# A change to a kernel

A Trainium2 kernel in raw Bass for eight cores. Each change is traced through the code before it is run; then its result is given, and at the end why.

## The inputs

From the reference program:

~~~python
D_MODEL = 1024
BATCH = 8
SEQ = 2048
DEPTH = 1
MEM_LEN = 256
ATT_HEADS = 8
ATT_KV_HEADS = 2
ATT_HEAD_DIM = 64
ATT_WIDTH = ATT_HEADS * ATT_HEAD_DIM
ATT_KV_WIDTH = ATT_KV_HEADS * ATT_HEAD_DIM
WINDOW = 128
ATT_BLOCK = 128
ROPE_THETA = 500000.0
ROPE_DIM = ATT_HEAD_DIM // 4
HG_HEADS = 4
HG_DIM = 128
HG_WIDTH = HG_HEADS * HG_DIM
HG_CHUNK = 64
MIX_WIDTH = ATT_WIDTH + HG_WIDTH
IN_COLS = ATT_WIDTH + 2 * ATT_KV_WIDTH + 4 * HG_WIDTH
X_HEADS = 4
X_HEAD_DIM = D_MODEL // X_HEADS
FFN_HIDDEN = -(-8 * D_MODEL // (3 * 256)) * 256
RMS_EPS = 1e-6
def setup_inputs(seed: int = 0) -> dict:
    key = jax.random.key(seed)
    ks = jax.random.split(key, 20)
    f32 = jnp.float32
    def w(k, shape, fan_in):
        return jax.random.normal(k, shape, f32) * (fan_in ** -0.5)
    def gain(k, shape):
        return 1.0 + 0.02 * jax.random.normal(k, shape, f32)
    x = jax.random.normal(ks[0], (BATCH, SEQ, D_MODEL), f32)
    mem = jax.random.normal(ks[1], (BATCH, MEM_LEN, D_MODEL), f32)
    offset = jax.random.randint(ks[2], (BATCH, 1), 0, 4096, dtype=jnp.int32)
    positions = offset + jnp.arange(SEQ, dtype=jnp.int32)[None, :]
    return {
        'x': x,
        'mem': mem,
        'positions': positions,
        'norm_mix': gain(ks[3], (DEPTH, D_MODEL)),
        'w_in': w(ks[4], (DEPTH, D_MODEL, IN_COLS), D_MODEL),
        'att_sinks': 0.5 * jax.random.normal(ks[5], (DEPTH, ATT_HEADS), f32),
        'att_out_gain': gain(ks[6], (DEPTH, ATT_WIDTH)),
        'hg_lb_logits': 0.5 * jax.random.normal(ks[7], (DEPTH + 1, HG_WIDTH), f32),
        'hg_out_gain': gain(ks[8], (DEPTH, HG_WIDTH)),
        'w_out': w(ks[9], (DEPTH, MIX_WIDTH, D_MODEL), MIX_WIDTH),
        'norm_xattn': gain(ks[10], (DEPTH, D_MODEL)),
        'norm_mem': gain(ks[11], (DEPTH, D_MODEL)),
        'w_xq': w(ks[12], (DEPTH, D_MODEL, D_MODEL), D_MODEL),
        'w_xkv': w(ks[13], (DEPTH, D_MODEL, 2 * D_MODEL), D_MODEL),
        'w_xo': w(ks[14], (DEPTH, D_MODEL, D_MODEL), D_MODEL),
        'norm_ffn': gain(ks[15], (DEPTH, D_MODEL)),
        'w_gate_up': w(ks[16], (DEPTH, D_MODEL, 2 * FFN_HIDDEN), D_MODEL),
        'w_down': w(ks[17], (DEPTH, FFN_HIDDEN, D_MODEL), FFN_HIDDEN),
        'norm_final': gain(ks[18], (D_MODEL,)),
    }
~~~

## The kernel

This version passes the check below. Parts that the changes do not touch are left out, as marked.

~~~python
import numpy as np
import concourse.bass as bass
import concourse.mybir as mybir
from concourse.bass_utils import run_bass_kernel_spmd
F32 = mybir.dt.float32
BF16 = mybir.dt.bfloat16
I32 = mybir.dt.int32
AF = mybir.ActivationFunctionType
ALU = mybir.AluOpType
S = 2048
DM = 1024
G = 512
# ... lines 13 to 51 left out
    def tick(self, key=None):
        self.n += 1
        if key is not None:
            self.log[key] = self.n
        return self.sem, self.step
    def at(self, key):
        return self.sem, self.log.get(key, 0) * self.step
# ... lines 59 to 62 left out
        self.before = None
# ... lines 64 to 67 left out
    def take(self, key, after=None):
        after, self.before = after or self.before, key
# ... lines 70 to 72 left out
    def back(self, key, tally):
        self.log["back", key] = (tally.name, tally.n)
# ... lines 75 to 88 left out
def _alloc(nc):
    M = Mem()
    M.xT = nc.dram_tensor("xT", [DM, S], F32, kind="ExternalInput").ap()
    M.memT = nc.dram_tensor("memT", [DM, MEM], F32, kind="ExternalInput").ap()
    M.pos = nc.dram_tensor("pos", [128, S], I32, kind="ExternalInput").ap()
    M.wu = nc.dram_tensor("wu", [NU, 128, 1024], F32, kind="ExternalInput").ap()
    M.prm = nc.dram_tensor("prm", [128, NPRM], F32, kind="ExternalInput").ap()
    M.cst = nc.dram_tensor("cst", [128, 6 * 128], F32, kind="ExternalInput").ap()
    M.yT = nc.dram_tensor("yT", [DM, S], F32, kind="ExternalOutput").ap()
    M.kvs = nc.dram_tensor("kvs", [128, 16 * MEM], BF16).ap()
    M.yv = M.yT.rearrange("(c p) t -> p c t", p=128)
    M.xv = M.xT.rearrange("(c p) t -> p c t", p=128)
    M.mv = M.memT.rearrange("(c p) t -> p c t", p=128)
    base = (nc.sbuf_base + 63) // 64 * 64
    def at(name, off, shape, dt):
        return nc.alloc_sbuf_tensor_at(name, shape, dt, offset=base + off)
# ... lines 105 to 115 left out
    M.X = [at("X%d" % g, O_X + 16384 * g, [128, 8, G], F32) for g in range(NGRP)]
    M.W = at("W", O_W, [128, NSLOT, 1024], BF16)
    M.H1 = [at("H1%d" % i, O_H1 + 8192 * i, [128, 8, G], BF16) for i in range(2)]
    M.ATT = [at("ATT%d" % i, O_MIX + 4096 * i, [128, 4, G], BF16) for i in range(2)]
    M.REC = [at("REC%d" % i, O_MIX + 8192 + 4096 * i, [128, 4, G], BF16) for i in range(2)]
    M.QA = at("QA", O_QKV, [128, 4, G], BF16)
    M.KA = at("KA", O_QKV + 4096, [128, 2, G], BF16)
    M.VA = at("VA", O_QKV + 6144, [128, 8, 128], BF16)
    new = run(O_X + 3 * 16384, O_W)
    M.COS = new("COS", [128, G], F32)
    M.SIN = new("SIN", [128, G], F32)
    M.T1 = new("T1", [128, G], F32)
    M.T2 = new("T2", [128, G], F32)
    M.PT = [new("PT%d" % i, [128, G], BF16) for i in range(4)]
    M.E = [new("E%d" % i, [128, G], BF16) for i in range(2)]
    M.QC = [new("QC%d" % i, [128, G], BF16) for i in range(2)]
    new = run(O_HG, nc.sbuf_usable_end - base)
    M.TH = [new("TH%d" % i, [128, G], F32) for i in range(2)]
    M.SQ = [new("SQ%d" % i, [128, G], F32) for i in range(2)]
    M.LG = [new("LG%d" % i, [128, G], F32) for i in range(2)]
    M.EN = [new("EN%d" % i, [128, G], F32) for i in range(2)]
    M.RO = [new("RO%d" % i, [128, G], F32) for i in range(2)]
    M.SG = [new("SG%d" % i, [128, G], F32) for i in range(2)]
    M.VR = [new("VR%d" % i, [128, G], BF16) for i in range(2)]
    M.QT = [new("QT%d" % i, [128, G], BF16) for i in range(2)]
    M.KT = [new("KT%d" % i, [128, G], BF16) for i in range(2)]
    M.KD = [new("KD%d" % i, [128, G], BF16) for i in range(2)]
    M.ST = [new("ST%d" % i, [128, 128], F32) for i in range(4)]
    M.SC = [new("SC%d" % i, [128, 128], F32) for i in range(4)]
    M.SGB = [new("SGB%d" % i, [128, 7, 128], BF16) for i in range(2)]
    M.SGC = [new("SGC%d" % i, [128, 128], BF16) for i in range(4)]
    M.AT = [new("AT%d" % i, [128, 2, G], F32) for i in range(2)]
    M.RA = new("RA", [128, 256], F32)
    assert 2 * O_HTF == 2 * O_HG + 32768
    new = run(O_TAIL, nc.sbuf_usable_end - base)
    M.DEN = new("DEN", [128, G], F32)
    M.NQ = [new("NQ%d" % i, [128, G], BF16) for i in range(2)]
    M.NR = new("NR", [128, G], F32)
    M.CB = new("CB", [128, 6, 128], BF16)
    M.PRM = new("PRM", [128, NPRM], F32)
    M.RST = new("RST", [128, G], BF16)
    M.LBT = new("LBT", [128, 20], F32)
    M.ES = new("ES", [128, 4], F32)
    M.EB = new("EB", [128, 4], F32)
    M.AQ = at("AQ", O_HG + 7 * 2048, [128, 2, G], BF16)
    M.MEMX = at("MEMX", O_X, [128, 8, MEM], F32)
    M.KV = at("KV", O_X, [128, 16, MEM], BF16)
    M.MN = at("MN", O_X + 8192, [128, 8, MEM], BF16)
    M.MQ = at("MQ", O_X + 12288, [128, 8, MEM], BF16)
    M.XVT = at("XVT", O_MIX, [128, 8, MEM], BF16)
    M.XW = at("XW", O_QKV, [128, 2, 1024], BF16)
    M.XE = [[at("XE%d%d" % (i, k), O_QKV + 4096 + 2048 * i + 1024 * k, [128, G], BF16) for k in range(2)] for i in range(2)]
    M.XO = [at("XO%d" % i, O_HG + 8192 * i, [128, 8, G], BF16) for i in range(2)]
    M.HTF = [at("HTF%d" % g, O_HTF + 8192 * g, [128, 8, G], BF16) for g in range(NGRP)]
    M.HID = at("HID", O_H1, [128, 8, S], BF16)
    M.GS = [at("GS%d" % i, O_QKV + 4096 + 2048 * i, [128, G], F32) for i in range(2)]
    M.NQ += [at("NQ%d" % (2 + i), O_TAIL - 2048 + 1024 * i, [128, G], BF16) for i in range(2)]
    M.NQ += [at("NQ%d" % (4 + i), O_QKV + 1024 * i, [128, G], BF16) for i in range(4)]
    M.FQ = [at("FQ%d" % c, O_HTF + 1024 * c, [128, G], BF16) for c in range(8)]
    M.PS = [nc.alloc_psum_tensor("PS%d" % i, [128, G], F32) for i in range(8)]
    M.PST = M.PS[4][:, :].bitcast(BF16)
    M.IDENT = M.CB[:, 0, :]
    M.ONES = M.CB[:, 1, :]
    M.PSW = M.CB[:, 2, :]
    M.MCUR = M.CB[:, 3, :]
    M.MPREV = M.CB[:, 4, :]
    M.MBLK = M.CB[:, 5, :]
# ... lines 183 to 206 left out
    q = [(x, g + 1) for x in QKV]
    return v + q[0:3] + [None] + q[3:7]
def works(hi, s):
    work = slots(hi)[s]
    return work if isinstance(work, list) else [work] if work else []
def ring_units(hi):
    lst = []
    for s in range(10):
        for work in works(hi, s):
            if work[0] == "kv":
                lst += [("kv", 2 * work[1] + k) for k in range(2)]
            elif work[0] == "xa":
                lst += [("xq", work[1] + k) for k in range(2 if work[1] % 2 == 0 else 0)]
            elif work[0] != "hv":
                lst.append(work)
    return lst
def _ring():
    lst = [(x, 0) for x in QKV[0:6]]
    for hi in range(NHALF):
        lst += ring_units(hi)
    return lst + [("wout", 2, m) for m in range(4, 8)] + [("xo", u) for u in range(6)] + [("wout", 3, m) for m in range(8)]
RINGPOS = {key: RING0 + i % 6 for i, key in enumerate(_ring())}
ASLOT = [0, 1, 2, 3, 6, 7, 8, 9]
BSLOT = [4, 5, 10, 11, 12, 13, 14, 15]
def slot_of(key):
    kind = key[0]
    if kind == "hg":
        return 8 * (key[2] // 2) + 2 * KIND[key[1]] + key[2] % 2
    if key in (("xo", 6), ("xo", 7)):
        return NSLOT + key[1] - 6
    if key == ("q3", 0):
        return slot_of(("hg", "g", 3))
    if key in RINGPOS:
        return RINGPOS[key]
    return (RING0 + key[1]) % NSLOT
def held(s):
    return ("hg", {v: k for k, v in KIND.items()}[s // 2 % 4], 2 * (s // 8) + s % 2)
def unit_of(key):
    kind = key[0]
    if kind == "hg":
        return U_HG + 4 * key[2] + {"f": 0, "q": 1, "g": 2, "v": 3}[key[1]]
    if kind in QKV:
        return {"k": U_KA, "v": U_VA, "qr": U_QR, "q0": U_QA, "q1": U_QA + 1, "q2": U_QA + 2, "q3": U_QA + 3}[kind]
    return {"wout": U_WO, "kv": U_KV, "xq": U_XQ, "xo": U_XO, "ffn": U_FFN}[kind] + key[-1]
class Plan:
    def __init__(self, nc, book):
        self.T = {}
# ... lines 254 to 260 stand in the diff
            self.T[name] = Tally(nc, name, book)
        for name in ["in_prm", "in_cst", "in_pos", "in_mem", "out_y", "in_kr", "in_qr0", "in_qr1", "in_qr2", "in_qr3", "out_kv", "in_xk", "in_xv"] + ["in_x0%d" % c for c in range(8)] + ["in_x%s%d" % (s, k) for s in ("1", "0r", "2", "3s", "2r", "3") for k in range(2)]:
            self.T[name] = Tally(nc, name, book, 16)
        for i in range(NSLOT + 2):
            self.T["w%d" % i] = Tally(nc, "w%d" % i, book, 16)
        def bufs(name, n):
            return [Buf("%s%d" % (name, i), book, self.T) for i in range(n)]
        self.ps = bufs("ps", 8)
        self.w = bufs("w", NSLOT + 2)
        self.h1 = bufs("h1", 2)
        self.nq = bufs("nq", 8)
        self.nr = bufs("nr", 1)[0]
        self.th, self.sq, self.lg, self.en = bufs("th", 2), bufs("sq", 2), bufs("lg", 2), bufs("en", 2)
        self.ro, self.sg, self.fq = bufs("ro", 2), bufs("sg", 2), bufs("fq", 8)
        self.vr, self.qt, self.kt, self.kd = bufs("vr", 2), bufs("qt", 2), bufs("kt", 2), bufs("kd", 2)
        self.pt, self.e, self.qc = bufs("pt", 4), bufs("e", 2), bufs("qc", 1)[0]
        self.at, self.ra, self.den = bufs("at", 2), bufs("ra", 1)[0], bufs("den", 1)[0]
        self.att, self.rec = bufs("att", 2), bufs("rec", 2)
        self.qa, self.ka, self.va = bufs("qa", 1)[0], bufs("ka", 2), bufs("va", 2)
        self.xe, self.xo, self.gs = bufs("xe", 4), bufs("xo", 2), bufs("gs", 2)
        self.bufs = (self.ps + self.w + self.h1 + self.nq + [self.nr] + self.th + self.sq + self.lg + self.en + self.ro + self.sg + self.fq
                     + self.vr + self.qt + self.kt + self.kd + self.pt + self.e + [self.qc] + self.at + [self.ra, self.den]
                     + self.att + self.rec + [self.qa] + self.ka + self.va + self.xe + self.xo + self.gs)
        self.bank = {}
        self.turn = 0
    def restart(self):
        for b in self.bufs:
            b.before = None
    def dense(self, key):
        self.bank[key] = self.turn
        self.turn = (self.turn + 1) % 3
        return self.bank[key]
def swa_combos(n):
    return [(kt, gg) for kt in ([1] if n == 0 else [0, 1]) for gg in range(2)]
def hg_bank(i):
    return 5 - i % 2
def hg_obank(i):
    return 5 + i % 2
def hg_sbank(i):
    return 3 + 2 * (i % 2)
def _ffn_order(t):
    n = len(THIRDS[t])
    if t == 0:
        return [(0, 0), (0, 1), (0, 2), (1, 0), (1, 1), (1, 2), (0, 3), (1, 3)] + [(jj, g) for jj in range(2, n) for g in range(NGRP)]
    return [(jj, g) for jj in range(n) for g in range(NGRP)]
FIN = [(0, 0, G), (1, 0, G), (2, 0, G), (3, 0, G // 2), (3, G // 2, G // 2)]
FFN_ORDER = [_ffn_order(t) for t in range(3)]
FFN_BASE = [0, 24, 46]
def pe_program(nc, M, P):
    pe, T, PS = nc.tensor, P.T, P.ps
# ... lines 311 to 331 left out
        if hi in SUMS:
# ... lines 333 to 375 left out
    def swap(x, g):
        src = M.KA[:, g % 2, :] if x == "k" else M.QC[0][:, :]
        pb = P.dense(("swap", x, g))
        pe.wait_ge(*T["act_copy"].at(("qc", x, g)))
# ... lines 380 to 459 left out
    def xo(g, m):
        key = ("xo", g, m)
        pb = P.dense(key)
        if g == 0 and m == 0:
            for h in range(4):
                pe.wait_ge(*T["act_copy"].at(("xb", h, 2)))
# ... lines 466 to 490 left out
                qkv(*work)
    def slot_swap(hi, s):
        for work in works(hi, s):
            if work[0] in ("k", "qr"):
                swap(*work)
    def hg_T(i):
        j = i % 2
        pe.wait_ge(*P.kt[j].full(("kt", i)))
        pe.wait_ge(*PS[4].take(("kdt", i)))
        for q in range(4):
            tr = pe.transpose(out=M.PST[:, q * 128:(q + 1) * 128], in_=M.KT[j][:, q * 128:(q + 1) * 128], identity=IDENT)
        tr.then_inc(*T["pe_hg"].tick())
        PS[4].fill(("kdt", i), T["pe_hg"])
    def hg_U(i):
        j = i % 2
        pe.wait_ge(*P.kd[j].full(("kdt", i)))
        pe.wait_ge(*P.vr[j].full(("v", i)))
        pe.wait_ge(*PS[6].take(("u", i)))
        pe.wait_ge(*PS[7].take(("u", i)))
        for c in range(8):
            q, hf = divmod(c, 2)
            pr = slice(hf * 64, (hf + 1) * 64)
            mm = pe.matmul(M.PS[6 + hf][:, q * 128:(q + 1) * 128], lhsT=M.KD[j][pr, q * 128:(q + 1) * 128],
                           rhs=M.VR[j][pr, q * 128:(q + 1) * 128], start=True, stop=True)
        mm.then_inc(*T["pe_hg"].tick(("u", i)))
        P.kd[j].back(("kdt", i), T["pe_hg"])
    def hg_A(i):
        j, xb = i % 2, hg_bank(i)
        pe.wait_ge(*P.qt[j].full(("qt", i)))
        pe.wait_ge(*PS[xb].take(("a", i)))
        for q in range(4):
            mm = pe.matmul(M.PS[xb][:, q * 128:(q + 1) * 128], lhsT=M.KT[j][:, q * 128:(q + 1) * 128],
                           rhs=M.QT[j][:, q * 128:(q + 1) * 128], start=True, stop=True)
        mm.then_inc(*T["pe_hg"].tick())
        PS[xb].fill(("a", i), T["pe_hg"])
        P.kt[j].back(("kt", i), T["pe_hg"])
    def hg_O(i):
        g, hd = divmod(i, 4)
        j, xb = i % 2, hg_obank(i)
        pe.wait_ge(*P.kt[j].full(("am", i)))
        pe.wait_ge(*PS[xb].take(("o", i)))
        for q in range(4):
            inter = [c for c in (2 * q, 2 * q + 1) if c > 0 or g > 0]
            mm = pe.matmul(M.PS[xb][:, q * 128:(q + 1) * 128], lhsT=M.VR[j][:, q * 128:(q + 1) * 128], rhs=M.KT[j][:, q * 128:(q + 1) * 128],
                           start=True, stop=False)
            for c in inter:
                if c == 0:
                    st = M.SGC[hd][:, :]
# ... lines 539 to 545 stand in the diff
        P.kt[j].back(("am", i), T["pe_hg"])
        P.qt[j].back(("qt", i), T["pe_hg"])
        P.vr[j].back(("v", i), T["pe_hg"])
    def hg_SS(i):
        j, sb = i % 2, hg_sbank(i)
        pe.wait_ge(*P.kd[j].full(("o2", i)))
        pe.wait_ge(*PS[sb].take(("ss", i)))
        pe.matmul(M.PS[sb][:, :], lhsT=ONES, rhs=M.KD[j][:, :], start=True, stop=True).then_inc(*T["pe_hg"].tick())
        PS[sb].fill(("ss", i), T["pe_hg"])
        P.kd[j].back(("o2", i), T["pe_hg"])
    def swa_sc(n, part):
        g, j = divmod(n, 4)
        q0 = j * 128
        for idx in range(2 * part, min(2 * part + 2, len(swa_combos(n)))):
            kt, gg = swa_combos(n)[idx]
            pr = slice(gg * 64, (gg + 1) * 64)
            kb = n - 1 + kt
            if j == 0 and idx == 0:
                pe.wait_ge(*T["in_kr"].at(g))
                for hh in range(4):
                    pe.wait_ge(*T["in_qr%d" % hh].at(g))
            pe.wait_ge(*PS[4 + idx % 2].take(("sc", n, idx)))
            pe.matmul(M.PS[4 + idx % 2][:, :].rearrange("p (a b) -> p a b", a=4), lhsT=M.KA[pr, kb // 4 % 2, (kb % 4) * 128:(kb % 4 + 1) * 128],
                      rhs=M.QA[pr, :, q0:q0 + 128], start=True, stop=True).then_inc(*T["pe_att"].tick())
            PS[4 + idx % 2].fill(("sc", n, idx), T["pe_att"])
        if part == 1 and j == 0 and g > 0:
            P.ka[(g - 1) % 2].back(g - 1, T["pe_att"])
        if part == 1 and j == 3:
            P.qa.back(g, T["pe_att"])
    def swa_av(n):
        g, j = divmod(n, 4)
        if j == 0:
            pe.wait_ge(*P.va[g % 2].full(g))
        pe.wait_ge(*PS[6].take(("so", n)))
        combos = swa_combos(n)
        last = len(combos) // 2 - 1
        for idx, (kt, gg) in enumerate(combos):
            kb = n - 1 + kt
            pe.wait_ge(*P.pt[idx].full(("pt", n, idx)))
            mm = pe.matmul(M.PS[6][gg * 64:(gg + 1) * 64, :], lhsT=M.VA[:, kb % 8, gg * 64:(gg + 1) * 64],
                           rhs=M.PT[idx][:, :], start=idx // 2 == 0, stop=idx // 2 == last)
        mm.then_inc(*T["pe_att"].tick())
        PS[6].fill(("so", n), T["pe_att"])
        if j == 0 and g > 0:
            P.va[(g - 1) % 2].back(g - 1, T["pe_att"])
        pe.wait_ge(*PS[7].take(("den", n)))
        for idx, (kt, gg) in enumerate(combos):
            mm = pe.matmul(M.PS[7][gg * 64:(gg + 1) * 64, :], lhsT=ONES[:, 0:64], rhs=M.PT[idx][:, :], start=idx // 2 == 0, stop=idx // 2 == last)
# ... lines 594 to 659 left out
    def x_scores(n):
        g, h = ITEMS[n]
        for b in range(4 if g == 0 else 0):
            pe.wait_ge(*T["act_copy" if b % 2 == 0 else "dve_copy"].at(("xa", h, b)))
# ... lines 664 to 703 left out
    for hi in range(NHALF):
# ... lines 705 to 804 left out
def act_program(nc, M, P):
    act, T, PS = nc.scalar, P.T, P.ps
    def root(key, pb, buf, dst, ncol, inv_n, after=None):
        act.wait_ge(*PS[pb].full(key))
        act.wait_ge(*buf.take(key, after))
        act.activation(out=dst[:, 0:ncol], in_=M.PS[pb][:, 0:ncol], func=AF.Ln, scale=inv_n, bias=EPS).then_inc(*T["act_r"].tick(("ln", key)))
        PS[pb].back(key, T["act_r"])
        act.wait_ge(*T["act_r"].at(("ln", key)))
        act.activation(out=dst[:, 0:ncol], in_=dst[:, 0:ncol], func=AF.Exp, scale=-0.5).then_inc(*T["act_r"].tick())
        buf.fill(key, T["act_r"])
    def square(tag, g, c, nq, src, ready, ncol=G, after=None):
# ... lines 816 to 818 left out
        act.activation(out=M.NQ[b][:, 0:ncol], in_=src, func=AF.Square).then_inc(*T["act_sq"].tick((tag, g, c)))
        P.nq[b].fill((tag, g, c), T["act_sq"])
# ... lines 821 to 825 left out
        if hi not in SUMS:
# ... lines 827 to 833 left out
    def copy_out(dst, key, pcols=G, src=None):
        pb = P.bank[key]
        act.wait_ge(*PS[pb].full(key))
        act.copy(out=dst, in_=M.PS[pb][:, 0:pcols]).then_inc(*T["act_copy"].tick(key))
        PS[pb].back(key, T["act_copy"])
    def qc_copy(x, g):
        pb = P.bank[x, g]
        if x in ("q0", "q1", "q2", "q3"):
            if x == "q0":
                act.wait_ge(*P.qa.take(g))
            copy_out(M.QA[:, int(x[1]), :], (x, g))
            return
        if x == "k":
            act.wait_ge(*P.ka[g % 2].take(g, g - 2))
            dst = M.KA[:, g % 2, :]
        else:
            dst = M.QC[0][:, :]
            for hh in range(4):
                act.wait_ge(*T["in_qr%d" % hh].at(g - 1))
        act.wait_ge(*PS[pb].full((x, g)))
        act.copy(out=dst, in_=M.PS[pb][:, :]).then_inc(*T["act_copy"].tick(("qc", x, g)))
    def va_copy(g):
        act.wait_ge(*P.va[g % 2].take(g, g - 2))
        copy_out(M.VA[:, 4 * (g % 2):4 * (g % 2) + 4, :].rearrange("p a b -> p (a b)"), ("v", g))
        P.va[g % 2].fill(g, T["act_copy"])
    def sin_tables(g):
        act.wait_ge(*T["dve_ang"].at(("cos", g)))
        act.activation(out=M.SIN[:, :], in_=M.SIN[:, :], func=AF.Sin, scale=M.PRM[:, 57:58]).then_inc(*T["act_sin"].tick())
        act.activation(out=M.COS[:, :], in_=M.COS[:, :], func=AF.Sin, scale=6.283185).then_inc(*T["act_sin"].tick(g))
    def hg_tanh(i):
        j, pb = i % 2, P.bank["hf", i]
        act.wait_ge(*PS[pb].full(("hf", i)))
        act.wait_ge(*P.th[j].take(i))
        act.activation(out=M.TH[j][:, :], in_=M.PS[pb][:, :], func=AF.Tanh, scale=0.5).then_inc(*T["act_gate"].tick(("tanh", i)))
        PS[pb].back(("hf", i), T["act_gate"])
    def hg_silu(kind, i):
        j, pb = i % 2, P.bank["h" + kind, i]
        buf, dst = (P.sq[j], M.SQ[j]) if kind == "q" else (P.sg[j], M.SG[j])
        act.wait_ge(*PS[pb].full(("h" + kind, i)))
        act.wait_ge(*buf.take(i))
        act.activation(out=dst[:, :], in_=M.PS[pb][:, :], func=AF.Silu).then_inc(*T["act_gate"].tick((kind, i)))
        PS[pb].back(("h" + kind, i), T["act_gate"])
        buf.fill(i, T["act_gate"])
    def hg_kdt(i):
        j = i % 2
        act.wait_ge(*PS[4].full(("kdt", i)))
        act.wait_ge(*P.kd[j].take(("kdt", i)))
        act.copy(out=M.KD[j][:, :], in_=M.PST[:, 0:512]).then_inc(*T["act_copy"].tick())
        PS[4].back(("kdt", i), T["act_copy"])
        P.kd[j].fill(("kdt", i), T["act_copy"])
    def hg_key(i):
# ... lines 885 to 890 stand in the diff
        act.wait_ge(*T["dve_state"].at((i - 2, "eb")))
        act.wait_ge(*T["act_gate"].at(("key", i)))
        act.activation(out=M.LG[j][:, :], in_=M.TH[j][:, :], func=AF.Ln, scale=-1.0, bias=1.0).then_inc(*T["act_gate"].tick(("ln", i)))
    def hg_exp(i):
        j = i % 2
        act.wait_ge(*T["dve_scan"].at(("b", i)))
        act.wait_ge(*P.en[j].take(i))
        act.activation(out=M.EN[j][:, :], in_=M.LG[j][:, :], func=AF.Exp, scale=-1.0).then_inc(*T["act_gate"].tick(("r", i)))
        act.activation(out=M.LG[j][:, :], in_=M.LG[j][:, :], func=AF.Exp).then_inc(*T["act_gate"].tick(("p", i)))
    def hg_v(i):
        j = i % 2
        act.wait_ge(*P.vr[j].take(("v", i)))
        copy_out(M.VR[j][:, :], ("hv", i))
        P.vr[j].fill(("v", i), T["act_copy"])
    def hg_o2(i):
        j, xb = i % 2, hg_obank(i)
        act.wait_ge(*PS[xb].full(("o", i)))
        act.wait_ge(*P.kd[j].take(("o2", i)))
        act.activation(out=M.KD[j][:, :], in_=M.PS[xb][:, :], func=AF.Square).then_inc(*T["act_sq"].tick(("o2", i)))
        P.kd[j].fill(("o2", i), T["act_sq"])
    def hg_root(i):
        root(("ss", i), hg_sbank(i), P.ro[i % 2], M.RO[i % 2], G, 1.0 / 128)
    def swa_exp(n, part):
        for idx in range(2 * part, min(2 * part + 2, len(swa_combos(n)))):
            act.wait_ge(*PS[4 + idx % 2].full(("sc", n, idx)))
            act.wait_ge(*P.e[idx % 2].take((n, idx)))
            act.activation(out=M.E[idx % 2][:, :], in_=M.PS[4 + idx % 2][:, :], func=AF.Exp, scale=0.125).then_inc(*T["act_exp"].tick())
            P.e[idx % 2].fill((n, idx), T["act_exp"])
            PS[4 + idx % 2].back(("sc", n, idx), T["act_exp"])
    def swa_den(n):
        act.wait_ge(*PS[7].full(("den", n)))
        act.wait_ge(*P.den.take(n))
        for hh in range(4):
            act.activation(out=M.DEN[:, hh * 128:(hh + 1) * 128], in_=M.PS[7][:, hh * 128:(hh + 1) * 128], func=AF.Ln,
                           bias=M.ES[:, hh:hh + 1]).then_inc(*T["act_r"].tick(("lnden", n)))
        PS[7].back(("den", n), T["act_r"])
        act.wait_ge(*T["act_r"].at(("lnden", n)))
        act.activation(out=M.DEN[:, :], in_=M.DEN[:, :], func=AF.Exp, scale=-1.0).then_inc(*T["act_r"].tick())
        P.den.fill(n, T["act_r"])
    def att_sq(hp):
        act.wait_ge(*P.at[hp % 2].full(hp))
        act.wait_ge(*P.en[1].take(("aq", hp)))
        act.activation(out=M.AQ[:, :, :], in_=M.AT[hp % 2][:, :, :], func=AF.Square).then_inc(*T["act_sq"].tick())
        P.en[1].fill(("aq", hp), T["act_sq"])
    def att_root(hp):
        root(("att", hp), 3, P.ra, M.RA, 256, 1.0 / 512)
    def norm_root(tag, g):
        root((tag, g), 3, P.nr, M.NR, MEM if tag == "mem" else G, 1.0 / DM)
# ... lines 939 to 946 left out
            elif work[0] == "xa":
                xa_copy(work[1])
            elif work[0] != "wout":
                qc_copy(*work)
    def kv_copy(p):
        if p % 2 == 0:
            copy_out(M.KV[:, 2 * p:2 * p + 2, :].rearrange("p a b -> p (a b)"), ("kv", p))
    def xa_copy(p):
        h, b = p // 2, 2 * (p % 2)
        s = ASLOT[2 * b]
        if h == 0:
            for k in range(2):
                act.wait_ge(*P.w[s + k].take("a", held(s + k)))
        pb = P.bank["xa", h, b]
        act.wait_ge(*PS[pb].full(("xa", h, b)))
        act.copy(out=M.W[:, s:s + 2, h * MEM:(h + 1) * MEM], in_=M.PS[pb][:, :].rearrange("p (a b) -> p a b", a=2)).then_inc(*T["act_copy"].tick(("xa", h, b)))
        PS[pb].back(("xa", h, b), T["act_copy"])
    def xb_copy(h):
        for b in (0, 2):
            s = BSLOT[2 * h + b // 2]
            act.wait_ge(*P.w[s].take("b", "xk" if h == 0 else held(s)))
            copy_out(M.W[:, s, 0:512], ("xb", h, b))
    def x_square(tag, g, c):
        first = {("n2", 1): ("n2", 0, 6 + c % 2) if c < 2 else ("n1", 0, c + 4) if c < 4 else None}
        square(tag, g, c, 8, M.X[g][:, c, :], T["dve_x"].at(("wout" if tag == "n2" else "xo", g, c)), after=first.get((tag, g)))
    def x_exp(n):
        for kt in range(2):
            pb = P.bank["xs", n, kt]
            act.wait_ge(*PS[pb].full(("xs", n, kt)))
            act.wait_ge(*P.xe[2 * (n % 2) + kt].take(n))
            act.activation(out=M.XE[n % 2][kt][:, :], in_=M.PS[pb][:, :], func=AF.Exp, scale=1.0 / 16).then_inc(*T["act_exp"].tick())
            PS[pb].back(("xs", n, kt), T["act_exp"])
            P.xe[2 * (n % 2) + kt].fill(n, T["act_exp"])
    def half(hi):
        a, b, c, d = 2 * hi, 2 * hi + 1, 2 * hi - 2, 2 * hi - 1
        n0, n1 = 2 * hi, 2 * hi + 1
        half_squares(hi, [0, 1])
        if hi > 0:
            hg_kdt(c)
        hg_tanh(a)
        hg_tanh(b)
        half_squares(hi, [2])
        hg_key(a)
        hg_silu("q", a)
        half_squares(hi, [3])
        if hi > 0:
            hg_kdt(d)
        hg_key(b)
# ... lines 995 to 1000 stand in the diff
            hg_silu("g", d)
# ... lines 1002 to 1011 stand in the diff
        slot(hi, 1)
        if hi > 0:
            hg_o2(d)
        if hi in SUMS and hi != 1:
            norm_root(*SUMS[hi])
        slot(hi, 2)
        swa_exp(n0, 0)
        slot(hi, 3)
        hg_exp(a)
        swa_exp(n0, 1)
        slot(hi, 4)
        hg_exp(b)
        swa_exp(n1, 0)
        slot(hi, 5)
        swa_den(n0)
        if hi > 0:
            att_root(hi - 1)
        swa_exp(n1, 1)
        slot(hi, 6)
        if hi > 0:
            hg_root(c)
        slot(hi, 7)
        if hi > 0:
            hg_root(d)
        if hi == 1:
            norm_root("mem", 0)
        swa_den(n1)
        slot(hi, 8)
        slot(hi, 9)
    act.wait_ge(*T["dve_set"].at("lb"))
    act.activation(out=M.LBT[:, 0:4], in_=M.LBT[:, 0:4], func=AF.Tanh, scale=0.5).then_inc(*T["act_set"].tick("lb"))
    act.activation(out=M.ES[:, :], in_=M.PRM[:, 58:62], func=AF.Exp).then_inc(*T["act_set"].tick("es"))
    act.activation(out=M.NR[:, 0:1], in_=M.PRM[:, 0:1], func=AF.Ln, scale=0.0, bias=1.0).then_inc(*T["act_set"].tick())
    for c in range(8):
        square("n1", 0, c, 4, M.X[0][:, c, :], x_ready(0, c))
    norm_root("n1", 0)
    sin_tables(0)
    for x in QKV:
        if x == "v":
            va_copy(0)
        else:
            qc_copy(x, 0)
    act.wait_ge(*T["dve_set"].at("lbt"))
    for hi in range(NHALF):
        half(hi)
# ... lines 1057 to 1066 stand in the diff
    att_root(7)
    xb_copy(2)
    hg_root(14)
    xb_copy(3)
    hg_root(15)
    for n in range(NIT):
        if n + 1 < NIT:
            x_exp(n + 1)
        for tag, g, c in XSQ.get(n, [])[0:2]:
            x_square(tag, g, c)
        act.wait_ge(*PS[3].full(("xd", n)))
        act.wait_ge(*P.den.take(("xd", n)))
        act.activation(out=M.DEN[:, :], in_=M.PS[3][:, :], func=AF.Ln).then_inc(*T["act_r"].tick(("lnx", n)))
        PS[3].back(("xd", n), T["act_r"])
        act.wait_ge(*T["act_r"].at(("lnx", n)))
        act.activation(out=M.DEN[:, :], in_=M.DEN[:, :], func=AF.Exp, scale=-1.0).then_inc(*T["act_r"].tick())
        P.den.fill(("xd", n), T["act_r"])
        for tag, g, c in XSQ.get(n, [])[2:]:
            x_square(tag, g, c)
        if n in XSUMS:
            norm_root(*XSUMS[n])
    for c in range(8):
        x_square("n3", 2, c)
    norm_root("n3", 2)
    for c in range(8):
        x_square("n3", 3, c)
    pair = 0
    for t, J in enumerate(THIRDS):
        for jj, g in FFN_ORDER[t]:
            pa = 4 + 2 * (pair % 2)
            act.wait_ge(*PS[pa].full((t, jj, g)))
            act.wait_ge(*P.gs[pair % 2].take((t, jj, g)))
            act.activation(out=M.GS[pair % 2][:, :], in_=M.PS[pa][:, :], func=AF.Silu).then_inc(*T["act_gate"].tick())
            PS[pa].back((t, jj, g), T["act_gate"])
            P.gs[pair % 2].fill((t, jj, g), T["act_gate"])
            pair += 1
            if t == 0 and (jj, g) == (0, 2):
                norm_root("n3", 3)
    def fin_squares(p, cs):
        g, t0, n = FIN[p]
        for c in cs:
            act.wait_ge(*T["dve_x"].at(("fin", p, c)))
            act.wait_ge(*P.fq[c].take((p, c)))
            act.activation(out=M.FQ[c][:, 0:n], in_=M.X[g][:, c, t0:t0 + n], func=AF.Square).then_inc(*T["act_sq"].tick())
            P.fq[c].fill((p, c), T["act_sq"])
    def fin_root(p):
        root(("fin", p), 3, P.nr, M.NR, FIN[p][2], 1.0 / DM)
    for p in range(len(FIN)):
# ... lines 1115 to 1119 left out
def dve_program(nc, M, P):
    dve, T, PS = nc.vector, P.T, P.ps
    GCOL = {"n1": 0, "n2": 8, "mem": 16, "n3": 24, "fin": 32}
    def scaled(tag, g, cs, src, dst, ncol=G):
        if cs[0] == 0:
            dve.wait_ge(*P.nr.full((tag, g)))
        for c in cs:
            col = GCOL[tag] + c
            dve.scalar_tensor_tensor(out=dst[:, c, 0:ncol], in0=src[:, c, 0:ncol], scalar=M.PRM[:, col:col + 1],
                                     in1=M.NR[:, 0:ncol], op0=ALU.mult, op1=ALU.mult).then_inc(*T["dve_h"].tick((tag, c, g)))
# ... lines 1130 to 1133 left out
        if hi not in SUMS:
# ... lines 1135 to 1159 left out
    def tables(g, step):
# ... lines 1161 to 1164 left out
        elif step == 1:
            dve.wait_ge(*t.at((g, 0)))
            dve.tensor_scalar(out=a, in0=a, scalar1=M.PRM[:, 56:57], scalar2=None, op0=ALU.mult).then_inc(*t.tick((g, 1)))
# ... lines 1168 to 1183 left out
        else:
            dve.wait_ge(*t.at((g, 7)))
            dve.tensor_tensor(out=M.COS[:, :], in0=a, in1=M.COS[:, :], op=ALU.subtract).then_inc(*t.tick(("cos", g)))
    def rope(x, g):
        t, pb, sb = T["dve_rope"], P.bank[x, g], P.bank["swap", x, g]
        dve.wait_ge(*T["act_sin"].at(g))
        if x == "qr":
            dve.wait_ge(*t.at(("k", g)))
        dve.wait_ge(*T["act_copy"].at(("qc", x, g)))
        dve.tensor_tensor(out=M.T1[:, :], in0=M.PS[pb][:, :], in1=M.COS[:, :], op=ALU.mult).then_inc(*t.tick())
        PS[pb].back((x, g), t)
        dve.wait_ge(*PS[sb].full(("swap", x, g)))
        dve.tensor_tensor(out=M.T2[:, :], in0=M.PS[sb][:, :], in1=M.SIN[:, :], op=ALU.mult).then_inc(*t.tick(("t2", x, g)))
        PS[sb].back(("swap", x, g), t)
        dve.wait_ge(*t.at(("t2", x, g)))
        if x == "k":
            dve.wait_ge(*T["in_kr"].at(g - 1))
        dve.tensor_tensor(out=M.QC[1 if x == "k" else 0][:, :], in0=M.T1[:, :], in1=M.T2[:, :], op=ALU.add).then_inc(*t.tick((x, g)))
    def add_x(key, g, m):
        pb = P.bank[key]
        dve.wait_ge(*PS[pb].full(key))
        dve.tensor_tensor(out=M.X[g][:, m, :], in0=M.PS[pb][:, :], in1=M.X[g][:, m, :], op=ALU.add).then_inc(*T["dve_x"].tick(key))
        PS[pb].back(key, T["dve_x"])
    def wout(g, m):
        if m == 0 and g != 1:
            for k in range(2):
                dve.wait_ge(*T["in_x%s%d" % ({0: "0r", 2: "2r", 3: "3"}[g], k)].at(0))
        pb = P.bank["wout", g, m]
        dve.wait_ge(*PS[pb].full(("wout", g, m)))
        dve.tensor_tensor(out=M.X[g][:, m, :], in0=M.PS[pb][:, :], in1=M.X[g][:, m, :], op=ALU.add).then_inc(*T["dve_x"].tick(("wout", g, m)))
        PS[pb].back(("wout", g, m), T["dve_x"])
    def hg_am(i):
        j, xb = i % 2, hg_bank(i)
        dve.wait_ge(*PS[xb].full(("a", i)))
        dve.tensor_tensor(out=M.KT[j][:, :].rearrange("p (a b) -> p a b", a=4), in0=M.PS[xb][:, :].rearrange("p (a b) -> p a b", a=4),
                          in1=M.MBLK.unsqueeze(1).broadcast_to([128, 4, 128]), op=ALU.mult).then_inc(*T["dve_mask"].tick())
        PS[xb].back(("a", i), T["dve_mask"])
        P.kt[j].fill(("am", i), T["dve_mask"])
    def hg_rec(i, c0, c1):
        t, j, hd = T["dve_state"], i % 2, i % 4
        for c in range(c0, c1):
            src = M.SC[hd] if c == 0 else M.ST[(c - 1) % 4]
            dst = M.SC[hd] if c == 7 else M.ST[c % 4]
            decay = M.EB[:, hd:hd + 1] if c == 0 else M.LG[j][:, c * 64 - 1:c * 64]
            if c == 0:
                dve.wait_ge(*T["pe_hg"].at(("u", i)))
            else:
                dve.wait_ge(*t.at((i, c - 1)))
# ... lines 1232 to 1240 stand in the diff
            PS[6].back(("u", i), t)
            PS[7].back(("u", i), t)
            dve.tensor_copy(out=M.EB[:, hd:hd + 1], in_=M.LG[j][:, 511:512]).then_inc(*t.tick((i, "eb")))
    def hg_og(i):
        j, xb, hd = i % 2, hg_obank(i), i % 4
        dve.wait_ge(*T["act_sq"].at(("o2", i)))
        dve.wait_ge(*P.sg[j].full(i))
        dve.scalar_tensor_tensor(out=M.SG[j][:, :], in0=M.PS[xb][:, :], scalar=M.PRM[:, 44 + hd:45 + hd], in1=M.SG[j][:, :],
                                 op0=ALU.mult, op1=ALU.mult).then_inc(*T["dve_mix"].tick(("og", i)))
        PS[xb].back(("o", i), T["dve_mix"])
    def hg_out(i):
        g, hd = divmod(i, 4)
        j, t = i % 2, T["dve_mix"]
        dve.wait_ge(*P.ro[j].full(("ss", i)))
        dve.wait_ge(*t.at(("og", i)))
        if hd == 0:
            dve.wait_ge(*P.rec[g % 2].take(g))
        dve.tensor_tensor(out=M.REC[g % 2][:, hd, :], in0=M.SG[j][:, :], in1=M.RO[j][:, :], op=ALU.mult).then_inc(*t.tick(("rec", i)))
        P.ro[j].back(("ss", i), t)
        P.sg[j].back(i, t)
    def hg_gate(i):
        j, t = i % 2, T["dve_gate"]
        dve.wait_ge(*T["act_gate"].at(("p", i)))
        dve.wait_ge(*P.kt[j].take(("kt", i), ("am", i - 2)))
        dve.tensor_tensor(out=M.KT[j][:, :], in0=M.TH[j][:, :], in1=M.EN[j][:, :], op=ALU.mult).then_inc(*t.tick())
        P.kt[j].fill(("kt", i), t)
        P.th[j].back(i, t)
        P.en[j].back(i, t)
        dve.wait_ge(*P.qt[j].take(("qt", i)))
        dve.tensor_tensor(out=M.QT[j][:, :], in0=M.SQ[j][:, :], in1=M.LG[j][:, :], op=ALU.mult).then_inc(*t.tick())
        P.qt[j].fill(("qt", i), t)
        P.sq[j].back(i, t)
    def hg_scan(i):
        j = i % 2
        dve.wait_ge(*T["act_gate"].at(("ln", i)))
        dve.tensor_tensor_scan(out=M.LG[j][:, :], data0=M.RST[:, :], data1=M.LG[j][:, :], initial=0.0, op0=ALU.mult,
                               op1=ALU.add).then_inc(*T["dve_scan"].tick(("b", i)))
    def swa_mask(n, part):
        for idx in range(2 * part, min(2 * part + 2, len(swa_combos(n)))):
            kt, gg = swa_combos(n)[idx]
            msk = M.MCUR if kt == 1 else M.MPREV
            dve.wait_ge(*P.e[idx % 2].full((n, idx)))
            dve.wait_ge(*P.pt[idx].take(("pt", n, idx)))
            dve.tensor_tensor(out=M.PT[idx][:, :].rearrange("p (a b) -> p a b", a=4), in0=M.E[idx % 2][:, :].rearrange("p (a b) -> p a b", a=4),
                              in1=msk.unsqueeze(1).broadcast_to([128, 4, 128]), op=ALU.mult).then_inc(*T["dve_mask"].tick())
            P.e[idx % 2].back((n, idx), T["dve_mask"])
            P.pt[idx].fill(("pt", n, idx), T["dve_mask"])
    def swa_att(n):
# ... lines 1289 to 1292 left out
        dve.tensor_tensor(out=M.AT[hp % 2][:, b, :], in0=M.PS[6][:, :], in1=M.DEN[:, :], op=ALU.mult).then_inc(*T["dve_mix"].tick(("at", n)))
# ... lines 1294 to 1296 left out
    def att_scale(hp, hh):
# ... lines 1298 to 1302 left out
        dve.scalar_tensor_tensor(out=M.ATT[g % 2][:, hh, 256 * k:256 * (k + 1)].rearrange("p (a b) -> p a b", a=2),
                                 in0=M.AT[hp % 2][:, :, hh * 128:(hh + 1) * 128], scalar=M.PRM[:, 40 + hh:41 + hh],
                                 in1=M.RA[:, :].rearrange("p (a b) -> p a b", a=2), op0=ALU.mult, op1=ALU.mult).then_inc(*T["dve_mix"].tick(("att", hh, g)))
# ... lines 1306 to 1385 left out
    dve.wait_ge(*T["act_set"].at("lb"))
    for k, (s1, s2) in enumerate([(0.25, -0.25), (-0.25, 0.25)]):
        dve.tensor_scalar(out=M.LBT[:, 4 * k + 4:4 * k + 8], in0=M.LBT[:, 0:4], scalar1=s1, scalar2=s2, op0=ALU.mult, op1=ALU.add).then_inc(*T["dve_set"].tick("lbt"))
# ... lines 1389 to 1399 left out
    for hi in range(NHALF):
# ... lines 1401 to 1427 left out
    def x_mul(n):
# ... lines 1429 to 1434 left out
        for kt in range(2):
            dve.wait_ge(*P.xe[2 * (n % 2) + kt].full(n))
            dve.tensor_tensor(out=M.XO[g % 2][:, 2 * h + kt, :], in0=M.XE[n % 2][kt][:, :], in1=M.DEN[:, :], op=ALU.mult).then_inc(*T["dve_mix"].tick(("xo", g, 2 * h + kt)))
# ... lines 1438 to 1460 left out
    for t, J in enumerate(THIRDS):
        for k, (jj, g) in enumerate(FFN_ORDER[t]):
            pa = 4 + 2 * (pair % 2)
            dve.wait_ge(*PS[pa + 1].full((t, jj, g)))
            dve.wait_ge(*P.gs[pair % 2].full((t, jj, g)))
            if k == 0:
                dve.wait_ge(*T["pe_proj"].at(("xs", NIT - 1, 1) if t == 0 else ("hid", t - 1, 7, 3)))
            dve.tensor_tensor(out=M.HID[:, jj, g * G:(g + 1) * G], in0=M.PS[pa + 1][:, :], in1=M.GS[pair % 2][:, :],
                              op=ALU.mult).then_inc(*T["dve_mix"].tick(("hid", t, jj, g)))
            PS[pa + 1].back((t, jj, g), T["dve_mix"])
            P.gs[pair % 2].back((t, jj, g), T["dve_mix"])
            pair += 1
            if t == 0 and 2 <= k <= 5:
                scaled("n3", 3, ALL[2 * (k - 2):2 * (k - 1)], M.X[3], M.HTF[3])
        if t < 2:
            for m in range(8):
                for g in range(NGRP):
                    add_x(("hid", t, m, g), g, m)
    def fin_add(p, m):
        g, t0, n = FIN[p]
        key = ("fin", p, m)
        pb = P.bank[key]
        dve.wait_ge(*PS[pb].full(key))
        x = M.X[g][:, m, t0:t0 + n]
        dve.tensor_tensor(out=x, in0=M.PS[pb][:, 0:n], in1=x, op=ALU.add).then_inc(*T["dve_x"].tick(key))
        PS[pb].back(key, T["dve_x"])
    def fin_scaled(p, cs):
        g, t0, n = FIN[p]
        if cs[0] == 0:
            dve.wait_ge(*P.nr.full(("fin", p)))
        for c in cs:
            x = M.X[g][:, c, t0:t0 + n]
            dve.scalar_tensor_tensor(out=x, in0=x, scalar=M.PRM[:, GCOL["fin"] + c:GCOL["fin"] + c + 1], in1=M.NR[:, 0:n],
                                     op0=ALU.mult, op1=ALU.mult).then_inc(*T["dve_h"].tick(("fin", c, p)))
        if cs[-1] == 7:
            P.nr.back(("fin", p), T["dve_h"])
    for p in range(len(FIN)):
        for m in range(8):
            fin_add(p, m)
            if p >= 1 and m >= 4:
                fin_scaled(p - 1, ALL[2 * m - 8:2 * m - 6])
    fin_scaled(len(FIN) - 1, ALL)
def pool_program(nc, M, P):
    pool, T = nc.gpsimd, P.T
    def load(key, after=None):
        s = slot_of(key)
        n = _unit_cols(unit_of(key))
        pool.wait_ge(*P.w[s].take(key, after))
# ... lines 1509 to 1523 stand in the diff
        pool.wait_ge(*T["pe_hg"].at(("o", i)))
        pool.tensor_scalar(out=M.SGC[hd][:, :], in0=M.SC[hd][:, :], scalar1=M.EB[:, hd:hd + 1], scalar2=1.0,
                           op0=ALU.mult, op1=ALU.mult).then_inc(*T["pool_state"].tick((i, 7)))
    def mem_squares():
        pool.wait_ge(*T["in_mem"].at(0))
        for k in range(4):
            pool.tensor_tensor(out=M.MQ[:, 2 * k:2 * k + 2, :], in0=M.MEMX[:, 2 * k:2 * k + 2, :], in1=M.MEMX[:, 2 * k:2 * k + 2, :],
                               op=ALU.mult).then_inc(*T["pool_sq"].tick("mem"))
    def half(hi):
        a, b, c, d = 2 * hi, 2 * hi + 1, 2 * hi - 2, 2 * hi - 1
# ... lines 1534 to 1545 stand in the diff
            mem_squares()
        for key in lst[8:]:
            load(key)
    pool.dma_start(out=M.CB[:, :, :].rearrange("p a b -> p (a b)"), in_=M.cst[:, :]).then_inc(*T["in_cst"].tick(0))
    pool.wait_ge(*T["in_x05"].at(0))
    for x in QKV:
        load((x, 0))
    for kind, hd in (("f", 0), ("f", 1), ("q", 0), ("q", 1), ("v", 0), ("v", 1), ("f", 2), ("f", 3), ("q", 2), ("q", 3), ("g", 0), ("g", 1), ("v", 2), ("v", 3), ("g", 2), ("g", 3)):
        load(("hg", kind, hd))
    pool.wait_ge(*T["dve_set"].at("zero"))
    for hi in range(NHALF):
        half(hi)
    for m in range(4, 8):
        load(("wout", 2, m))
    for u in range(2):
        load(("xo", u))
# ... lines 1562 to 1571 stand in the diff
        load(("ffn", v))
    for v in range(6, len(FFN_UNITS)):
        s = slot_of(("ffn", v))
        load(("ffn", v), None if v >= NSLOT else "a" if s in ASLOT else "b")
def sp_program(nc, M, P):
    sp, T = nc.sync, P.T
    def x_load(name, g, src, k):
        sp.dma_start(out=M.X[g][:, 4 * k:4 * k + 4, :], in_=M.xv[:, 4 * k:4 * k + 4, src * G:(src + 1) * G]).then_inc(*T["in_x%s%d" % (name, k)].tick(0))
    def pos_load(g):
        sp.dma_start(out=M.T1[:, :].bitcast(I32), in_=M.pos[:, g * G:(g + 1) * G]).then_inc(*T["in_pos"].tick(g))
    def rope_rows(g):
        sp.wait_ge(*T["dve_rope"].at(("k", g)))
        sp.dma_start(out=M.KA[0:128:4, g % 2, :], in_=M.QC[1][0:128:4, :]).then_inc(*T["in_kr"].tick(g))
        sp.wait_ge(*T["dve_rope"].at(("qr", g)))
        for hh in range(4):
            sp.wait_ge(*T["act_copy"].at(("q%d" % hh, g)))
            sp.dma_start(out=M.QA[0:128:4, hh, :], in_=M.QC[0][hh:128:4, :]).then_inc(*T["in_qr%d" % hh].tick(g))
    sp.dma_start(out=M.PRM[:, :], in_=M.prm[:, :]).then_inc(*T["in_prm"].tick(0))
    for c in range(8):
        sp.dma_start(out=M.X[0][:, c, :], in_=M.xT[c * 128:(c + 1) * 128, 0:G]).then_inc(*T["in_x0%d" % c].tick(0))
    pos_load(0)
    rope_rows(0)
    pos_load(1)
    sp.wait_ge(*P.w[slot_of(("hg", "q", 1))].full(("hg", "q", 1)))
    for k in range(2):
        x_load("1", 1, 1, k)
    sp.wait_ge(*T["dve_h"].at(("n1", 7, 0)))
    sp.dma_start(out=M.MEMX[:, :, :], in_=M.mv[:, :, :]).then_inc(*T["in_mem"].tick(0))
    sp.wait_ge(*P.w[slot_of(("hg", "g", 3))].full(("hg", "g", 3)))
    for k in range(2):
        x_load("2", 2, 2, k)
    rope_rows(1)
    pos_load(2)
    sp.wait_ge(*T["dve_h"].at(("n1", 7, 2)))
    for k in range(2):
        x_load("3s", 2, 3, k)
    for p in (6, 7):
        sp.wait_ge(*T["act_copy" if p % 2 == 0 else "dve_copy"].at(("kv", p)))
    sp.dma_start(out=M.kvs[:, :], in_=M.KV[:, :, :].rearrange("p a b -> p (a b)")).then_inc(*T["out_kv"].tick(0))
    sp.wait_ge(*T["out_kv"].at(0))
    for k in range(2):
        x_load("0r", 0, 0, k)
    rope_rows(2)
    pos_load(3)
    sp.wait_ge(*T["dve_h"].at(("n1", 7, 3)))
    for k in range(2):
        x_load("2r", 2, 2, k)
    rope_rows(3)
# ... lines 1620 to 1635 left out
    M = _alloc(nc)
    P = Plan(nc, book)
# ... lines 1638 to 1761 left out
~~~

## The check

Each version is built for the chip and then run in the instruction-level simulator with its race detector on. The run must end, and the outputs must be finite and agree with the reference within bounds. A version can fail by a data race, a semaphore race, a deadlock, NaN or inf, wrong values, a read of memory that it has not written, or a refusal by the build. The simulator fills memory that was never written with NaN and refuses most reads of bytes that still belong to an earlier tile.

## Change 1, to the kernel above

~~~diff
--- before.py
+++ after.py
@@ -254,7 +254,7 @@
         for name in (
             "none",
             "pe_sum", "pe_proj", "pe_att", "pe_hg",
-            "act_sq", "act_r", "act_copy", "act_exp", "act_gate", "act_sin", "act_set",
+            "act_sq", "act_r", "act_copy", "act_exp", "act_gate", "act_sin", "act_set", "act_state",
             "dve_h", "dve_x", "dve_rope", "dve_ang", "dve_mask", "dve_mix", "dve_scan", "dve_state", "dve_copy", "dve_set",
             "dve_gate", "pool_state", "pool_sq",
         ):
@@ -539,7 +539,7 @@
                     pe.wait_ge(*T["pool_state"].at((i - 4, 7)))
                 else:
                     st = M.SGB[j][:, c - 1, :]
-                    pe.wait_ge(*T["pool_state"].at((i, c - 1)))
+                    pe.wait_ge(*T["act_state"].at((i, c - 1)))
                 mm = pe.matmul(M.PS[xb][:, c * 64:(c + 1) * 64], lhsT=st, rhs=M.QT[j][:, c * 64:(c + 1) * 64], start=False, stop=c == inter[-1])
         mm.then_inc(*T["pe_hg"].tick(("o", i)))
         PS[xb].fill(("o", i), T["pe_hg"])
@@ -885,6 +885,14 @@
         j, hd = i % 2, i % 4
         act.wait_ge(*T["act_gate"].at(("tanh", i)))
         act.activation(out=M.TH[j][:, :], in_=M.TH[j][:, :], func=AF.Identity, scale=M.LBT[:, 4 + hd:5 + hd], bias=M.LBT[:, 8 + hd:9 + hd]).then_inc(*T["act_gate"].tick(("key", i)))
+    def hg_states(i):
+        t, j = T["act_state"], i % 2
+        for c in range(7):
+            act.wait_ge(*T["dve_state"].at((i, c)))
+            if c == 0:
+                act.wait_ge(*T["pe_hg"].at(("o", i - 2)))
+            act.activation(out=M.SGB[j][:, c, :], in_=M.ST[c % 4][:, :], func=AF.Identity, scale=M.LG[j][:, c * 64 + 63:c * 64 + 64]).then_inc(*t.tick((i, c)))
+        P.lg[j].back(i, t)
     def hg_ln(i):
         j = i % 2
         act.wait_ge(*P.lg[j].take(i))
@@ -995,6 +1003,7 @@
         hg_silu("q", b)
         half_squares(hi, [4, 5])
         if hi > 0:
+            hg_states(c)
             hg_silu("g", c)
             half_squares(hi, [6, 7])
             att_sq(hi - 1)
@@ -1002,10 +1011,12 @@
         if hi == 1:
             norm_root(*SUMS[hi])
             hg_o2(c)
+            hg_states(d)
         if hi % 2 == 1 and hi < 7:
             sin_tables(hi // 2 + 1)
         if hi > 1:
             hg_o2(c)
+            hg_states(d)
         hg_ln(a)
         slot(hi, 0)
         hg_ln(b)
@@ -1057,10 +1068,12 @@
     hg_silu("g", 14)
     hg_kdt(14)
     hg_kdt(15)
+    hg_states(14)
     att_sq(7)
     hg_silu("g", 15)
     x_exp(0)
     hg_o2(14)
+    hg_states(15)
     xb_copy(0)
     hg_o2(15)
     xb_copy(1)
@@ -1232,9 +1245,9 @@
             if c == 7:
                 dve.wait_ge(*T["pool_state"].at((i - 4, 7)))
             elif c >= 4:
-                dve.wait_ge(*T["pool_state"].at((i, c - 4)))
+                dve.wait_ge(*T["act_state"].at((i, c - 4)))
             elif c == 0:
-                dve.wait_ge(*T["pool_state"].at((i - 1, 6)))
+                dve.wait_ge(*T["act_state"].at((i - 1, 6)))
             dve.scalar_tensor_tensor(out=dst[:, :], in0=src[:, :], scalar=decay,
                                      in1=M.PS[6 + c % 2][:, (c // 2) * 128:(c // 2 + 1) * 128], op0=ALU.mult, op1=ALU.add).then_inc(*t.tick((i, c)))
         if c1 == 8:
@@ -1509,15 +1522,6 @@
         dst = M.W[:, s, 0:n] if s < NSLOT else M.XW[:, s - NSLOT, 0:n]
         pool.dma_start(out=dst, in_=M.wu[unit_of(key), :, 0:n]).then_inc(*T["w%d" % s].tick())
         P.w[s].fill(key, T["w%d" % s])
-    def hg_states(i):
-        t, j = T["pool_state"], i % 2
-        for c in range(7):
-            pool.wait_ge(*T["dve_state"].at((i, c)))
-            if c == 0:
-                pool.wait_ge(*T["pe_hg"].at(("o", i - 2)))
-            pool.tensor_scalar(out=M.SGB[j][:, c, :], in0=M.ST[c % 4][:, :], scalar1=M.LG[j][:, c * 64 + 63:c * 64 + 64], scalar2=1.0,
-                               op0=ALU.mult, op1=ALU.mult).then_inc(*t.tick((i, c)))
-        P.lg[j].back(i, t)
     def hg_carry(i):
         hd = i % 4
         pool.wait_ge(*T["dve_state"].at((i, "eb")))
@@ -1534,12 +1538,9 @@
         lst = ring_units(hi)
         for key in lst[0:6]:
             load(key)
-        if hi > 0:
-            hg_states(c)
-            hg_states(d)
         for key in lst[6:8]:
             load(key)
-        if hi > 0:
+        if 0 < hi < 7:
             hg_carry(c)
             hg_carry(d)
         if hi == 1:
@@ -1562,10 +1563,8 @@
     pool.wait_ge(*P.qa.take("xw", 3))
     for u in (6, 7):
         load(("xo", u))
-    hg_states(14)
     for u in range(2, 6):
         load(("xo", u))
-    hg_states(15)
     for m in range(8):
         load(("wout", 3, m))
     for v in range(6):
~~~

### Trace

1. The hunks, in order.
 - Plan: one new Tally name, `"act_state"`, default step.
 - `hg_O`: the wait before reading `SGB[j][:, c-1, :]` goes from `pool_state` to `act_state`.
 - ACT: new `hg_states(i)`, reading `ST[c % 4]` and `LG[j]`, writing `SGB[j]`, releasing `P.lg[j]`.
 - `half`: `hg_states(c)` before `hg_silu("g", c)`, and `hg_states(d)` after `hg_o2(c)` in both branches.
 - Tail of ACT: `hg_states(14)` after the two `hg_kdt`; `hg_states(15)` after `hg_o2(14)`.
 - DVE `hg_rec`: chunks 4 to 6 and chunk 0 wait on `act_state`; chunk 7 keeps `pool_state`.
 - Pool: `hg_states` and its four calls go; `hg_carry` runs only for `0 < hi < 7`.

2. Is the new instruction legal and equal in value? Old: `ST * LG * 1.0` into BF16. New: `func=AF.Identity, scale=M.LG[j][:, c * 64 + 63:c * 64 + 64]`, a [128,1] F32 pointer, F32 input, BF16 output, all in SBUF. The Trainium skill's ScalarE page gives `func(scale * in + bias)` with a per-partition pointer scale. `hg_key` already uses Identity with a pointer scale, and `sin_tables` a pointer scale without a bias. Identity keeps the product. No bytes are allocated; one semaphore is added.

3. Does each (i, c) key exist? `hg_states` ticks c = 0..6. `hg_O` asks for c-1 = 0..6 for c = 1..7. `hg_rec` asks for (i, 0..2) at c = 4..6 and (i-1, 6) at c = 0; for i = 0 that key is absent and `log.get(key,0)` makes the wait empty, which is right at the start. Calls cover c, d for hi = 1..7, so i = 0..13, then 14 and 15. Values are 7i + c + 1: (0,0) is 1, (8,3) is 60, (15,6) is 112. Only ACT increments, from one FIFO queue, so one count means one event.

4. Is the scale column read before it is complete? `LG[j]` is written by `hg_exp` on ACT, tick `("p", i)`; queue order alone is not taken as enough. Each `hg_states` step waits `dve_state` at (i, c). `hg_rec(i)` c = 0 waits `pe_hg` `("u", i)`; `hg_U` needs `KD` from the transpose of `KT`, and `hg_gate` wrote `KT` after waiting `act_gate` `("p", i)`. That chain passes through the completion of the second Exp. Closed.

5. Are `ST` slots reused too early? `ST[0]` is rewritten at c = 4 after `act_state (i, 0)`, `ST[1]` at c = 5 after (i, 1), `ST[2]` at c = 6 after (i, 2). `ST[3]` of chunk 3 is rewritten at c = 3 of i+1, behind c = 0's wait for (i, 6). For i = 9, chunk 0 waits (8, 6), which is 63, covering all seven reads. Chunk 7 writes `SC`, not `ST`. Closed.

6. `SGB[j]` overwritten while PE reads? `if c == 0: act.wait_ge(*T["pe_hg"].at(("o", i - 2)))` remains, and `hg_O(i-2)` ticks on its last matmul; the Trainium skill's TensorE page has matmuls complete in program order. PE's own read waits (i, c-1). Closed.

7. `LG` release. `P.lg[j].back(i, t)` now names `act_state` at (i, 6). DVE still reads `LG[j]` at chunk 7 (column 447) and in the EB copy (column 511). `hg_ln` also waits `dve_state (i - 2, "eb")`, after both. In a half, `hg_states(c)` and `hg_states(d)` stand before `hg_ln(a)` and `hg_ln(b)`, so ACT does not wait on its own later work. Closed.

8. Removed carries. `hg_carry` now runs for i = 0..11. Its consumers are `hg_O` with (i - 4, 7) at c = 0 and `hg_rec` with (i - 4, 7) at c = 7. The largest i is 15, asking for 11. Carries 12 and 13 fed nothing printed. `hg_carry` waits `eb` and `("o", i)`, neither needing the removed pool work directly.

9. Memory shared at the tail. O_HTF = O_HG + 16384. `XO[1]` lies over LG and EN; HTF reaches the later part with `ST` and `SGB`. Can a writer beat `hg_states(15)`? The first `XO[1]` use belongs to item g = 1. `x_mul` waits `P.xe[...].full(n)` from `x_exp(n)`, and for n ≥ 1 ACT issues that in the item loop, after `hg_states(15)` on the strict-FIFO queue. `x_exp(0)` comes before it but is for g = 0, whose `XO[0]` covers TH and SQ. `PE` hg_O(15) also waits (15, 6). Any pool_state wait in left-out lines would now find a missing key; none is printed, so nothing is charged.

10. Pool is freed earlier. Loads formerly behind `hg_states` still do `pool.wait_ge(*P.w[s].take(key, after))`, and `XW` still waits `P.qa.take("xw", 3)`. No printed load relied on the state work for its order.

11. Deadlock is the serious suspicion: ACT now blocks where Pool did. For `hg_states(c)`, `dve_state (c, k)` needs U(c). ACT has already issued `hg_kdt(c)`, `hg_kdt(d)`, and the hf/hq gates. VR(c) and LG(c) come from the previous half. Within the loop, chunk 4 needs `act_state (c, 0)`, which ACT has issued before waiting for chunk 4. U(d) needs PS6/PS7 back from `hg_rec(c)`, which can now finish. No ring in the printed lines.

12. For `hg_states(d)`: preceding ACT work is `hg_silu("g", c)`, squares 6 and 7, `att_sq`, `hg_silu("g", d)`, at hi = 1 `norm_root`, and `hg_o2(c)`. `hg_o2(c)` needs O(c), which needs (c, 0..6), issued earlier. Would DVE stop in `hg_rec(d)` at chunk 4 before feeding one of these? `att_sq(hi - 1)` needs `P.at` from `swa_att`, whose denominator is issued by ACT at slot 7 of the previous half. The DVE order (lines 1306 to 1385) and PE order (594 to 659) are left out. `sin_tables` at hi = 3, 5 also precedes `hg_states(d)` and needs `("cos", g)`; its place on DVE is unprinted.

13. How much new constraint is that? Formerly `hg_o2(c)` already forced the states of c to finish by that point of ACT, and `hg_ln(b)` already forced `eb` of d after slot 0. So the new demand on d is moved ahead only by `hg_ln(a)` and slot 0, and at hi = 1 also by `sin_tables`. A ring could come, for example, from DVE placing `hg_scan(a)` or a slot-0 consumer before `hg_rec(d)`, or from PE summing squares 6 and 7 before U(c). Neither is shown, and three dense banks let PE run past undrained projections. Tail: `hg_kdt(15)` precedes `hg_states(14)`, and `hg_o2(14)` follows it, so the printed order there agrees.

14. Weighing: data orders, keys, releases and the last carries all close. The riskiest new access is ACT's read of `ST` and `LG`, closed by the `dve_state` waits and `hg_rec`'s `act_state` waits, with `P.lg[j]` and `eb` together guarding the overwrite of LG. A hang through the unprinted DVE and PE order stays possible, but no printed line forms a cycle. The forecast is a pass.

Verdict before the run: it passes the check (chance of passing: 73 in 100).

### Result

The version passed the check. It also gave the right result on a Trainium2 chip.

## Why change 1 passed

A near version failed with a data race:

~~~text
RaceCondition: Single-core race (core 0)
WRITE(HTF2_131) without proper synchronization with prior op READ(SC0_93) which is Pool instruction #106, but this WRITE is only synchronized with Pool instructions through #97.
Prior Instruction I-11780 :  PL TensorScalarPtr out=[dt.bfloat16@SGC0_99_set:[[128, 128], [1, 128]]] in=[dt.float32@SC0_93_set:[[128, 128], [1, 128]], dt.float32@EB_115_set:[[4, 128], [1, 1]], 1] op0=AluOpType.mult reverse0=False op1=AluOpType.mult reverse1=False apply_transpose=False is_tensor_scalar_addr=False is_scalar_tensor_tensor=False is_tensor_tensor_scan=False negate_second_output=False  update:S[pool_state]++1
[cut]
~~~

From that version to this one:

~~~diff
--- before.py
+++ after.py
@@ -1541,5 +1541,5 @@
         for key in lst[6:8]:
             load(key)
-        if hi > 0:
+        if 0 < hi < 7:
             hg_carry(c)
             hg_carry(d)
~~~

The weak point is the last two carries. From `M.HTF` and `assert 2 * O_HTF == 2 * O_HG + 32768`, `HTF[2]` starts 32768 bytes past `O_HG`; the listed sizes put `SC` at 34816 to 36864 there, inside it. Before the change, Pool issued `hg_states(14)` and `hg_states(15)` after `hg_carry(13)`, and `hg_rec` and `hg_O` waited on their `pool_state` counts, which lie past every carry. The change moves those waits to `act_state`. The remaining printed `pool_state` waits ask for `(i - 4, 7)`, at most (11, 7).

The near version kept `if hi > 0:`, so carries 12 and 13 ran with no printed wait for them. Its message names a Pool read of `SC0` into `SGC0`, Pool instruction #106, against a write of `HTF2` synchronized only through #97; with `hd = i % 4` the reads of `SC0` are carries 0, 4, 8 and 12, and of these only carry 12 has no printed wait.

`if 0 < hi < 7:` drops both. Twelve carries remain, and `hg_rec(15)`, on DVE, waits for the last at chunk 7 before the later writes of `HTF[2]`. No printed line consumes carry 12 or 13. The rule comes from the message: a write must be ordered after another engine's earlier reads of the same bytes. ACT's `ST` reads are likely covered by `norm_root("n3", 2)`, issued later on ACT, though the `HTF[2]` writer is left out.

The trace in hindsight. The outcome was right, but the decisive risk was passed over. Step 8 found that carries 12 and 13 "fed nothing printed" without asking what would order their `SC` reads. Step 9 noted that HTF reaches `ST` and `SGB`, then closed only `XO[1]`, leaving the `HTF[2]` overlap with `SC` unexamined. Step 9 is also false in "Any pool_state wait in left-out lines would now find a missing key": carries 0 to 11 still tick (i, 7), twelve keys. Steps 11 to 13 rested partly on left-out PE and DVE order; the result settles their deadlock doubt for this program.

To carry over. When waits move from one engine's semaphore to another's, list the older engine's remaining instructions, and check that each read of memory that is later reused still has a wait after it; drop those whose results nobody uses.
